# A change to a kernel

A Trainium2 kernel in Tile. Each change is traced through the code before it is run; then its result is given, and at the end why.

## The inputs

From the reference program:

~~~python
D_MODEL = 1024
BATCH = 1
SEQ = 512
DEPTH = 2
GRID_W = 64
CTX_LEN = 256
N_MIXERS = 3
EPS = 1e-6
POOL_WINDOWS = (2, 4, 8, 16)
POOL_GROUPS = 4
POOL_GW = D_MODEL // POOL_GROUPS
HEAD_DIM = 128
N_HEADS = D_MODEL // HEAD_DIM
N_KV_HEADS = N_HEADS // 2
QKV_WIDTH = (N_HEADS + 2 * N_KV_HEADS) * HEAD_DIM
ROPE_BASE = 10000.0
Q_BLOCK = 128
CHUNK = 128
GMLP_HALF = 2 * D_MODEL
GMLP_GROUPS = 8
GMLP_GW = GMLP_HALF // GMLP_GROUPS
D_FF = 4 * D_MODEL
kernel_name = "hybrid_pool_gqa_gmlp_dit_block"
_drawn_inputs = setup_inputs
def setup_inputs(seed: int = 0) -> dict:
    key = jax.random.key(seed)
    ks = jax.random.split(key, 24)
    f32 = jnp.float32
    D = D_MODEL
    nP, nA, nG = n_layers_of(0), n_layers_of(1), n_layers_of(2)
    def nrm(k, shape, s):
        return jax.random.normal(k, shape, f32) * s
    return {
        "x": nrm(ks[0], (BATCH, SEQ, D), 1.0),
        "c": nrm(ks[1], (BATCH, D), 1.0),
        "ctx": nrm(ks[2], (BATCH, CTX_LEN, D), 1.0),
        "c_ctx": nrm(ks[3], (D,), 1.0),
        "ada_w": nrm(ks[4], (DEPTH, D, 6 * D), 0.5 * D ** -0.5),
        "ada_b": nrm(ks[5], (DEPTH, 6 * D), 0.02),
        "norm_g": 1.0 + nrm(ks[6], (DEPTH, 2, D), 0.02),
        "mlp_w1": nrm(ks[7], (DEPTH, D, D_FF), D ** -0.5),
        "mlp_w2": nrm(ks[8], (DEPTH, D_FF, D), D_FF ** -0.5),
        "pool_w": nrm(ks[9], (nP, POOL_GROUPS, POOL_GW, POOL_GW), POOL_GW ** -0.5),
        "pool_scale": 1.0 + nrm(ks[10], (nP, D), 0.02),
        "attn_w_qkv": nrm(ks[11], (nA, D, QKV_WIDTH), D ** -0.5),
        "attn_w_o": nrm(ks[12], (nA, N_HEADS * HEAD_DIM, D), (N_HEADS * HEAD_DIM) ** -0.5),
        "attn_q_g": 1.0 + nrm(ks[13], (nA, HEAD_DIM), 0.02),
        "attn_k_g": 1.0 + nrm(ks[14], (nA, HEAD_DIM), 0.02),
        "gm_w_in": nrm(ks[15], (nG, D, 2 * GMLP_HALF), D ** -0.5),
        "gm_ln_g": 1.0 + nrm(ks[16], (nG, GMLP_HALF), 0.02),
        "gm_ln_b": nrm(ks[17], (nG, GMLP_HALF), 0.02),
        "gm_ws": nrm(ks[18], (nG, GMLP_GROUPS, CHUNK, CHUNK), CHUNK ** -0.5),
        "gm_bs": nrm(ks[19], (nG, GMLP_GROUPS, CHUNK), 0.02),
        "gm_w_out": nrm(ks[20], (nG, GMLP_HALF, D), GMLP_HALF ** -0.5),
        "final_g": 1.0 + nrm(ks[21], (D,), 0.02),
    }
def setup_inputs(seed=0):
    import zlib
    import numpy as np
    out = dict(_drawn_inputs(seed))
    spreads = {}
    factors = {'ctx': 5.938,
     'norm_g': 4.136,
     'pool_scale': 8.0,
     'attn_q_g': 26.809,
     'attn_k_g': 28.134,
     'final_g': 7.471}
    for name, (base, spread) in spreads.items():
        noise = np.random.default_rng([zlib.crc32(name.encode()), seed]).standard_normal(out[name].shape)
        drawn = base * np.exp(spread * noise) if base else spread * noise
        out[name] = __import__('jax').numpy.asarray(drawn.astype(out[name].dtype))
    for name, factor in factors.items():
        out[name] = (out[name] * factor).astype(out[name].dtype)
    return out
~~~

## The kernel

This version passes the check below. Lines that stand in the diff are not repeated here, as marked.

~~~python
import math
from contextlib import ExitStack
import concourse.bass as bass
import concourse.tile as tile
from concourse import mybir
from concourse._compat import with_exitstack
F32 = mybir.dt.float32
F32R = mybir.dt.float32r
AF = mybir.ActivationFunctionType
ALU = mybir.AluOpType
AX = mybir.AxisListType
P = 128
D = 1024
KT = D // P
SEQ = 512
CTX = 256
T = SEQ + CTX
FF = 4096
CH = 256
NCH = FF // CH
HD = 128
NH = 8
NKV = 4
EPS = 1e-6
WINDOWS = (2, 4, 8, 16)
PAD = 8
PADW = PAD + SEQ + PAD + CTX + PAD
LAT0 = PAD
CTX0 = PAD + SEQ + PAD
# ... lines 30 to 60 stand in the diff
        return new(aux, [P, 512], F32, "aux")
    def hilo(hi, lo, src, lo_eng=dve):
        act.activation(hi, src, AF.Copy)
        lo_eng.tensor_tensor(lo, src, hi.bitcast(F32), op=ALU.subtract)
    ident = const.tile([P, P], F32, tag="ident", name="ident")
    nc.sync.dma_start(ident, eye)
    pcol = const.tile([P, 8, KT], F32, tag="pcol", name="pcol")
# ... lines 68 to 76 stand in the diff
    nc.sync.dma_start(edges, edge)
    ones = const.tile([P, P], F32, tag="ones", name="ones")
    dve.memset(ones, 1.0)
    ones_r = const.tile([P, P], F32R, tag="ones_r", name="ones_r")
    act.activation(ones_r, ones, AF.Copy)
    neghalf = const.tile([P, 8], F32, tag="neghalf", name="neghalf")
    pool.memset(neghalf, -0.5)
    mod = [const.tile([P, 48, 2], F32, tag=f"mod{i}", name=f"mod{i}") for i in range(2)]
    am = [[const.tile([P, KT, 2], F32, tag=f"am{i}{j}", name=f"am{i}{j}") for j in range(2)] for i in range(2)]
    gp = const.tile([P, KT, 2], F32, tag="gp", name="gp")
    s_f = const.tile([P, KT, 4], F32, tag="s_f", name="s_f")
    cc = pcol[:, 6:8, :].rearrange("p s k -> p k s")
    th = new(sm, [P, KT, 2], F32, "sm16")
    act.activation(th, cc, AF.Tanh, scale=0.5)
    th2 = new(sm, [P, KT, 2], F32, "sm16")
# ... lines 92 to 101 stand in the diff
        raw = new(raws, [P, 1024], F32, "raw")
        nc.sync.dma_start(raw, src)
        hilo(t[:, 0], t[:, 1], raw, lo_eng)
        return t
    def a_scale(i, j, k0, k1):
        ns = 1 if i and j else 2
        g = pcol[:, 2 * i + j, k0:k1].unsqueeze(2).to_broadcast([P, k1 - k0, ns])
        s = (1 + 3 * j) * 8
        dve.scalar_tensor_tensor(am[i][j][:, k0:k1, :ns], mod[i][:, s + k0 : s + k1, :ns], 1.0, g, op0=ALU.add, op1=ALU.mult)
    def ada_done(i, b):
        k0 = 4 * (b % 2)
        if b // 2 in (1, 4):
            a_scale(i, b // 2 // 3, k0, k0 + 4)
        if i == 0 and b // 2 == 2:
            g = pcol[:, 4, k0 : k0 + 4].unsqueeze(2).to_broadcast([P, 4, 2])
            dve.tensor_tensor(gp[:, k0 : k0 + 4], mod[0][:, 16 + k0 : 20 + k0], g, op=ALU.mult)
    def ada0_block(b):
# ... lines 119 to 135 stand in the diff
        pt = ps_aux()
        for c in range(4):
            pe.transpose(pt[:, 4 * c : 4 * c + 4], row[:, c * P : c * P + P], ident[:4, :4])
        tmp = new(sm, [P, 4, 2], F32, "sm8")
        dve.tensor_reduce(tmp, pt[:, :16].rearrange("p (c s e) -> p c s e", c=4, s=2), axis=AX.X, op=ALU.add)
        bias = bcol[:, 0, 4 * b : 4 * b + 4].unsqueeze(2).to_broadcast([P, 4, 2])
        dve.tensor_tensor(mod[0][:, 4 * b : 4 * b + 4], tmp, bias, op=ALU.add)
# ... lines 143 to 155 stand in the diff
                        dve.tensor_scalar(acc[:, s], w, scal, None, op0=ALU.mult)
# ... lines 157 to 163 stand in the diff
            pe.matmul(ps, ones_r, r[:, 1], start=False, stop=True)
            dg = new(sc, [P, 4, P], F32, "sc")
            dve.tensor_tensor(dg, ps.rearrange("p (c q) -> p c q", c=4),
                              ident.unsqueeze(1).to_broadcast([P, 4, P]), op=ALU.mult)
            col = new(sm, [P, 4], F32, "sm8")
            dve.tensor_reduce(col, dg, axis=AX.X, op=ALU.add)
            dve.tensor_tensor(mod[1][:, 4 * b : 4 * b + 4, s], col, bcol[:, 1, 4 * b : 4 * b + 4], op=ALU.add)
        ada_done(1, b)
    def hs(k0, k1, c0, n):
# ... lines 173 to 179 stand in the diff
        for k in range(0, KT, w):
            dst = acc if k == 0 and w == 1 else new(rp, [P, w, n], F32, "r")
            act.activation(dst if w > 1 else (dst if dst is acc else dst[:, 0]), hs(k, k + w, c0, n) if w > 1 else hs(k, k + 1, c0, n)[:, 0], AF.Square)
            if w > 1:
                if k == 0:
                    dve.tensor_tensor(acc, dst[:, 0], dst[:, 1], op=ALU.add)
                else:
                    dve.tensor_tensor(acc, acc, dst[:, 0], op=ALU.add)
                    dve.tensor_tensor(acc, acc, dst[:, 1], op=ALU.add)
            elif k:
                dve.tensor_tensor(acc, acc, dst[:, 0], op=ALU.add)
        m = n // P
        ps = ps_aux()
        for i in range(m):
            pe.matmul(ps[:, i : i + 1], acc[:, i * P : i * P + P], ones[:, :1], start=True, stop=True)
        var = new(sm, [P, m], F32, "sm8")
        dve.tensor_scalar(var, ps[:, :m], 1.0 / D, EPS, op0=ALU.mult, op1=ALU.add)
        rr = new(sm, [P, m], F32, "sm8")
        pool.tensor_tensor(rr, var, neghalf[:, :m], op=ALU.pow)
        ps = ps_aux()
        for i in range(m):
            dg = new(sm, [P, P], F32, "dg")
# ... lines 202 to 217 stand in the diff
        dve.scalar_tensor_tensor(h, ps, gate[:, dt, s : s + 1], h, op0=ALU.mult, op1=ALU.add)
    def blocks_of(ranges):
        for c0, n in ranges:
            while n > 0:
# ... lines 222 to 246 stand in the diff
            for t in range(2):
                for wx in range(2):
                    lhs = ws[t][:, wx, dt * P : dt * P + P]
                    for ax in range(2 - wx):
                        for c0, n in blocks_of(ranges):
                            pe.matmul(ps[:, c0 : c0 + n], lhs, a[:, t, ax, c0 : c0 + n],
# ... lines 253 to 267 stand in the diff
                pa, pc = prev
                ws = [load_w(w2[i, 2 * pc + t]) for t in range(2)]
                if c < NCH:
                    m2_chunk(ws, pa, gate, [(0, total)])
                else:
                    for rng, after in last:
                        m2_chunk(ws, pa, gate, [rng])
# ... lines 275 to 294 stand in the diff
        for kk in range(2):
            k = 2 * g + kk
            for s, c0, n, p0 in segs:
                t = a[:, kk, p0 : p0 + n]
                dve.scalar_tensor_tensor(t, hs(k, k + 1, c0, n)[:, 0], am[0][0][:, k, s : s + 1], rb[:, c0 : c0 + n],
                                         op0=ALU.mult, op1=ALU.mult)
                act.activation(t, t, AF.Identity, bias=mod[0][:, k, s : s + 1])
        eng = pool if g == 3 else dve
        cur, free = a, [ping, buf[:, 1]]
        lo_, hi_ = 0, PADW
        for step in range(g + 1):
            nxt = free[step % 2]
            l, r = (1, 0) if step == 0 else (2 ** (step - 1), 2 ** (step - 1))
            lo_, hi_ = lo_ + l, hi_ - r
            eng.tensor_tensor(nxt[:, :, lo_:hi_], cur[:, :, lo_ - l : hi_ - l], cur[:, :, lo_ + r : hi_ + r], op=ALU.add)
            cur = nxt
        for s, c0, n, p0 in segs:
            for e in range(2):
                v = cur[:, :, p0 + e * (n - PAD) : p0 + e * (n - PAD) + PAD]
                pool.tensor_tensor(v, v, edges[:, g, e].unsqueeze(1).to_broadcast([P, 2, PAD]), op=ALU.mult)
# ... lines 315 to 321 stand in the diff
                for wx in range(2):
                    o = (g % 2) * 512 + kc * 256 + d * P
# ... lines 324 to 330 stand in the diff
    for b in (6, 8, 7, 9):
# ... lines 332 to 341 stand in the diff
            ada0_block(11)
# ... lines 343 to 485 stand in the diff
            for k in range(0, KT, 4):
                t = new(wp, [P, 4, n], F32, "w")
                for kk in range(4):
                    dve.scalar_tensor_tensor(t[:, kk], hs(k + kk, k + kk + 1, c0, n)[:, 0],
                                             pcol[:, 5, k + kk : k + kk + 1], rb[:, c0 : c0 + n],
# ... lines 491 to 498 stand in the diff
    return np.moveaxis(a.reshape(a.shape[:-1] + (a.shape[-1] // P, P)), -1, 0)
def arrays_of(inputs):
    import numpy as np
    x, ctx = np.asarray(inputs["x"])[0], np.asarray(inputs["ctx"])[0]
    xt = np.concatenate([x, ctx], 0).T.reshape(KT, P, T).transpose(1, 0, 2)
    ng = np.asarray(inputs["norm_g"])
    cols = np.stack([ng[0, 0], ng[0, 1], ng[1, 0], ng[1, 1], np.asarray(inputs["pool_scale"])[0],
                     np.asarray(inputs["final_g"]), np.asarray(inputs["c"])[0], np.asarray(inputs["c_ctx"])])
    adaw = np.asarray(inputs["ada_w"]).reshape(2, 4, 2, P, 12, 512).transpose(0, 4, 1, 3, 2, 5).reshape(2, 12, 4, P, 1024)
    w1 = np.asarray(inputs["mlp_w1"]).reshape(2, KT, P, FF // P, P).transpose(0, 3, 2, 1, 4).reshape(2, FF // P, P, D)
# ... lines 509 to 523 stand in the diff
    pos = np.arange(SEQ)
# ... lines 525 to 538 stand in the diff
    import concourse.bacc as bacc
    from concourse.bass_utils import run_bass_kernel_spmd
    nc = bacc.Bacc("TRN2", target_bir_lowering=False, num_devices=1)
    named, args = {}, []
    for i, a in enumerate(arrays_of(inputs)):
        named[f"in_{i}_dram"] = a
        args.append(nc.dram_tensor(f"in_{i}_dram", a.shape, F32, kind="ExternalInput").ap())
    args.append(nc.dram_tensor("out_0_dram", (P, KT, SEQ), F32, kind="ExternalOutput").ap())
    with tile.TileContext(nc) as tc:
        dit_block_kernel(tc, *args)
    r = run_bass_kernel_spmd(nc, [named], core_ids=[0])
    got = np.asarray(r.results[0]["out_0_dram"])
    return np.ascontiguousarray(got.transpose(2, 1, 0).reshape(1, SEQ, D))
~~~

## The check

Each version is built for the chip and then run in the instruction-level simulator with its race detector on. The run must end, and the outputs must be finite and agree with the reference within bounds. A version can fail by a data race, a semaphore race, a deadlock, NaN or inf, wrong values, a read of memory that it has not written, or a refusal by the build. The simulator fills memory that was never written with NaN and refuses most reads of bytes that still belong to an earlier tile. Tile gives a tile its slot at its first write; tiles of one tag take their slots in the order in which the code first writes them, while other ready work may be reordered; a deadlock over slots is found when the kernel is built. The race detector takes semaphore waits and drains, with what follows from them, as order. Queue order serves between TensorE's matmuls and transposes, except in the row-tile case below; on another engine it does not order a compute instruction's write after an earlier compute instruction's read, whatever the distance. It also counts as data races, when nothing orders them, two engines on one PSUM bank and 32-partition quadrant, reads included; two matmuls from different row tiles of one tiling mode into one bank and quadrant; and two Pool instructions in which different Q7 cores both read or both write the same 16 partitions, the cores being counted from each operand's start partition. A wait on an engine's compute instruction covers its earlier compute instructions. Most reads of SBUF or PSUM bytes last written under another tensor's name are refused, padding included.

## Change 1, to the kernel above

~~~diff
--- before.py
+++ after.py
@@ -30,31 +30,34 @@
 GRID_W = 64
 QKW = 3 * SEQ + CTX
 PASSES = ((0, 0), (0, 1), (1, 0))
-ADA_R = (0, 2, 3, 4, 6, 9, 10, 11)
+ADA_R = (0, 2, 1, 3, 10, 11)
 @with_exitstack
 def dit_block_kernel(ctx: ExitStack, tc: tile.TileContext, xT, cols, adab, adaw, w1, w2, wqkv, wo,
-                     poolw, gvec, rope, edge, eye, out):
+                     poolw, gvec, rope, edge, eye, perm, out):
     nc = tc.nc
     act, dve, pool, pe = nc.scalar, nc.vector, nc.gpsimd, nc.tensor
-    def sb(name, bufs):
-        return ctx.enter_context(tc.tile_pool(name=name, bufs=bufs))
-    const = sb("const", 1)
-    big = sb("big", 1)
-    wp = sb("wp", 4)
-    raws = sb("raws", 2)
-    ap_ = sb("ap", 2)
-    rp = sb("rp", 2)
-    qkp = sb("qkp", 2)
-    vp = sb("vp", 2)
-    op = sb("op", 2)
-    sc = sb("sc", 4)
-    sm = sb("sm", 4)
-    mm = ctx.enter_context(tc.tile_pool(name="mm", bufs=3, space=bass.MemoryType.PSUM))
-    aux = ctx.enter_context(tc.tile_pool(name="aux", bufs=2, space=bass.MemoryType.PSUM))
+    def sb(stack, name, bufs):
+        return stack.enter_context(tc.tile_pool(name=name, bufs=bufs))
+    def psum(stack, n_mm, n_aux):
+        return [stack.enter_context(tc.tile_pool(name=n, bufs=b, space=bass.MemoryType.PSUM))
+                for n, b in (("mm", n_mm), ("aux", n_aux))]
+    const = sb(ctx, "const", 1)
+    big = sb(ctx, "big", 1)
+    wp = sb(ctx, "wp", 4)
+    ap_ = sb(ctx, "ap", 2)
+    rp = sb(ctx, "rp", 2)
+    sc = sb(ctx, "sc", 4)
+    sm = sb(ctx, "sm", 4)
+    mc = sb(ctx, "mc", 2)
+    scope = ExitStack()
+    raws = sb(scope, "raws", 6)
+    pp = sb(scope, "pp", 1)
+    mm, aux = psum(scope, 3, 2)
     uid = [0]
-    def new(p, shape, dt, tag):
+    def new(p, shape, dt, tag, bufs=None):
         uid[0] += 1
-        return p.tile(shape, dt, tag=tag, name=f"{tag}{uid[0]}")
+        kw = {"bufs": bufs} if bufs else {}
+        return p.tile(shape, dt, tag=tag, name=f"{tag}{uid[0]}", **kw)
     def ps_mm():
         return new(mm, [P, 1024], F32, "mm")
     def ps_aux():
@@ -68,9 +71,6 @@
     nc.sync.dma_start(pcol, cols)
     h_lat = big.tile([P, KT, SEQ], F32, tag="h_lat", name="h_lat")
     h_ctx = big.tile([P, KT, CTX], F32, tag="h_ctx", name="h_ctx")
-    for k in range(0, KT, 4):
-        nc.sync.dma_start(h_lat[:, k : k + 4], xT[:, k : k + 4, :SEQ])
-        nc.sync.dma_start(h_ctx[:, k : k + 4], xT[:, k : k + 4, SEQ:])
     bcol = const.tile([P, 2, 48], F32, tag="bcol", name="bcol")
     nc.sync.dma_start(bcol, adab)
     edges = const.tile([P, 4, 2, PAD], F32, tag="edges", name="edges")
@@ -92,10 +92,10 @@
     dve.scalar_tensor_tensor(th2, th, 1.0, cc, op0=ALU.add, op1=ALU.mult)
     dve.memset(s_f, 0.0)
     dve.tensor_scalar(s_f[:, :, 0::2], th2, 0.5, None, op0=ALU.mult)
-    s_rt = new(op, [P, KT, P], F32R, "o")
-    s_z = new(op, [P, KT, P], F32, "o")
+    s_rt = new(pp, [P, KT, P], F32R, "s_rt")
+    s_z = new(sm, [P, P], F32, "dg")
     dve.memset(s_z, 0.0)
-    dve.tensor_copy(s_rt, s_z)
+    dve.tensor_copy(s_rt, s_z.unsqueeze(1).to_broadcast([P, KT, P]))
     hilo(s_rt[:, :, 0:4:2], s_rt[:, :, 1:4:2], s_f[:, :, 0::2])
     def load_w(src, lo_eng=dve):
         t = new(wp, [P, 2, 1024], F32R, "w")
@@ -119,17 +119,17 @@
         ps = ps_mm()
         if b in ADA_R:
             for u in range(4):
-                t = load_w(adaw[0, b, u], pool)
+                t = load_w(adaw[0, b, u])
                 for kk in range(2):
                     for x in range(2):
                         pe.matmul(ps[:, :512], s_rt[:, 2 * u + kk], t[:, x, kk * 512 : kk * 512 + 512],
                                   start=u + kk + x == 0, stop=u + kk + x == 5)
         else:
-            for u in range(2):
-                t = new(ap_, [P, 2, 1024], F32, "act")
-                nc.sync.dma_start(t, adaw[0, b, 2 * u : 2 * u + 2].rearrange("u p c -> p u c"))
-                for kk in range(4):
-                    pe.matmul(ps[:4, :512], s_f[:, 4 * u + kk], t[:, kk // 2, (kk % 2) * 512 : (kk % 2) * 512 + 512],
+            for u in range(4):
+                t = new(raws, [P, 1024], F32, "raw")
+                nc.sync.dma_start(t, adaw[0, b, u])
+                for kk in range(2):
+                    pe.matmul(ps[:4, :512], s_f[:, 2 * u + kk], t[:, kk * 512 : kk * 512 + 512],
                               start=u + kk == 0, stop=u + kk == 4)
         row = new(sc, [4, 512], F32, "sc")
         act.activation(row, ps[:4, :512], AF.Copy)
@@ -143,13 +143,13 @@
         ada_done(0, b)
     def ada1_block(b):
         streams = (0, 1) if b < 4 else (0,)
-        acc = new(vp, [P, 2, 512], F32, "v")
-        for u in range(2):
-            t = new(qkp, [P, 2, 1024], F32, "qk")
-            nc.sync.dma_start(t, adaw[1, b, 2 * u : 2 * u + 2].rearrange("u p c -> p u c"))
-            for kk in range(4):
-                w = t[:, kk // 2, (kk % 2) * 512 : (kk % 2) * 512 + 512]
-                kt = 4 * u + kk
+        acc = new(pp, [P, 2, 512], F32, "acc")
+        for u in range(4):
+            t = new(raws, [P, 1024], F32, "raw")
+            nc.sync.dma_start(t, adaw[1, b, u])
+            for kk in range(2):
+                w = t[:, kk * 512 : kk * 512 + 512]
+                kt = 2 * u + kk
                 for s in streams:
                     scal = s_f[:, kt, 2 * s : 2 * s + 1]
                     if kt == 0:
@@ -157,7 +157,7 @@
                     else:
                         dve.scalar_tensor_tensor(acc[:, s], w, scal, acc[:, s], op0=ALU.mult, op1=ALU.add)
         for s in streams:
-            r = new(op, [P, 2, 512], F32R, "o")
+            r = new(pp, [P, 2, 512], F32R, "acc_r")
             hilo(r[:, 0], r[:, 1], acc[:, s])
             ps = ps_aux()
             pe.matmul(ps, ones_r, r[:, 0], start=True, stop=False)
@@ -173,7 +173,15 @@
         if c0 < SEQ:
             return h_lat[:, k0:k1, c0 : c0 + n]
         return h_ctx[:, k0:k1, c0 - SEQ : c0 - SEQ + n]
-    rb = const.tile([P, T], F32, tag="rb", name="rb")
+    rb = pp.tile([P, T], F32, tag="rb", name="rb")
+    def new_m(name, ctx_too=True):
+        parts = [[big.tile([P, KT, SEQ], F32R, tag=t, name=f"{name}_{t}") for t in ("m_hi", "m_lo")]]
+        if ctx_too:
+            parts.append([mc.tile([P, KT, CTX], F32R, tag="mc", name=f"{name}_c{i}") for i in range(2)])
+        return parts
+    def ms(m, x, k, c0, n):
+        s = 0 if c0 < SEQ else 1
+        return m[s][x][:, k, c0 - s * SEQ : c0 - s * SEQ + n]
     def rstd(c0, n):
         acc = new(sc, [P, n], F32, "sc")
         w = 512 // n
@@ -202,16 +210,16 @@
             dve.tensor_scalar(dg, ident, rr[:, i : i + 1], None, op0=ALU.mult)
             pe.matmul(ps[:, i * P : i * P + P], ones, dg, start=True, stop=True)
         act.activation(rb[:, c0 : c0 + n], ps[:, :n], AF.Copy)
-    def modulated(i, j, c0, n, m_hi, m_lo):
+    def modulated(i, j, c0, n, m):
         s = 0 if c0 < SEQ else 1
         for k in range(KT):
             t = new(sc, [P, n], F32, "sc")
             dve.scalar_tensor_tensor(t, hs(k, k + 1, c0, n)[:, 0], am[i][j][:, k, s : s + 1], rb[:, c0 : c0 + n],
                                      op0=ALU.mult, op1=ALU.mult)
             b = mod[i][:, 24 * j + k, s : s + 1]
-            hi = m_hi[:, k, c0 : c0 + n]
+            hi = ms(m, 0, k, c0, n)
             act.activation(hi, t, AF.Identity, bias=b)
-            dve.scalar_tensor_tensor(m_lo[:, k, c0 : c0 + n], t, b, hi.bitcast(F32), op0=ALU.add, op1=ALU.subtract)
+            dve.scalar_tensor_tensor(ms(m, 1, k, c0, n), t, b, hi.bitcast(F32), op0=ALU.add, op1=ALU.subtract)
     def add_gated(dt, ps, gate, c0, n):
         s = 0 if c0 < SEQ else 1
         h = hs(dt, dt + 1, c0, n)[:, 0]
@@ -222,25 +230,25 @@
                 k = min(n, 512 - c0 % 512)
                 yield c0, k
                 c0, n = c0 + k, n - k
-    def m1_tile(w, t, a, m_hi, m_lo, groups):
-        ps = ps_mm()
+    def m1_chunk(ws, a, m, groups):
+        pss = [ps_mm() for _ in ws]
         for ranges in groups:
-            for k in range(KT):
-                for wx in range(2):
-                    lhs = w[:, wx, k * P : k * P + P]
-                    for ax in range(2 - wx):
-                        for c0, n in blocks_of(ranges):
-                            pe.matmul(ps[:, c0 : c0 + n], lhs, (m_hi, m_lo)[ax][:, k, c0 : c0 + n],
-                                      start=k + wx + ax == 0, stop=k == KT - 1 and wx == 1)
-        n0 = min(c for rs in groups for c, _ in rs)
-        n1 = max(c + n for rs in groups for c, n in rs)
-        r = new(rp, [P, T], F32, "r")
-        rr = r[:, n0:n1]
-        act.activation(rr, ps[:, n0:n1], AF.Relu)
-        hi = a[:, t, 0, n0:n1]
-        act.activation(hi, rr, AF.Square)
-        dve.tensor_tensor(rr, rr, rr, op=ALU.mult)
-        dve.tensor_tensor(a[:, t, 1, n0:n1], rr, hi.bitcast(F32), op=ALU.subtract)
+            for w, ps in zip(ws, pss):
+                for k in range(KT):
+                    for wx in range(2):
+                        lhs = w[:, wx, k * P : k * P + P]
+                        for ax in range(2 - wx):
+                            for c0, n in blocks_of(ranges):
+                                pe.matmul(ps[:, c0 : c0 + n], lhs, ms(m, ax, k, c0, n),
+                                          start=k + wx + ax == 0, stop=k == KT - 1 and wx == 1)
+        n = max(c + n for rs in groups for c, n in rs)
+        for t, ps in enumerate(pss):
+            r = new(rp, [P, T], F32, "r")[:, :n]
+            act.activation(r, ps[:, :n], AF.Relu)
+            hi = a[:, t, 0, :n]
+            act.activation(hi, r, AF.Square)
+            act.activation(r, r, AF.Square)
+            dve.tensor_tensor(a[:, t, 1, :n], r, hi.bitcast(F32), op=ALU.subtract)
     def m2_chunk(ws, a, gate, ranges):
         for dt in range(KT):
             ps = ps_mm()
@@ -253,15 +261,17 @@
                                       start=t + wx + ax == 0, stop=t == 1 and wx == 1)
             for c0, n in blocks_of(ranges):
                 add_gated(dt, ps[:, c0 : c0 + n], gate, c0, n)
-    def mlp(i, m_hi, m_lo, total, last, first=None, between=None):
+    def mlp(i, m, total, last, first=None, between=None):
         gate = mod[i][:, 40:48]
         prev = None
         for c in range(NCH + 1):
             if c < NCH:
                 a = new(ap_, [P, 2, 2, T], F32R, "act")
-                for t in range(2):
-                    w = load_w(w1[i, 2 * c + t])
-                    m1_tile(w, t, a, m_hi, m_lo, first if c == 0 and first else [[(0, total)]])
+                if c == 0 and first:
+                    m1_chunk([load_w(w1[i, t]) for t in range(2)], a, m, first)
+                else:
+                    for t in range(2):
+                        m1_chunk([load_w(w1[i, 2 * c + t])], a[:, t : t + 1], m, [[(0, total)]])
                 if between:
                     between(c)
             if prev is not None:
@@ -275,20 +285,24 @@
                         after()
             if c < NCH:
                 prev = (a, c)
-    m_hi = big.tile([P, KT, T], F32R, tag="m_hi", name="m_hi")
-    m_lo = big.tile([P, KT, T], F32R, tag="m_lo", name="m_lo")
-    for b in (0, 2, 1, 3):
+    m = new_m("p")
+    for b in (0, 2):
+        ada0_block(b)
+    for k in range(0, KT, 4):
+        nc.sync.dma_start(h_lat[:, k : k + 4], xT[:, k : k + 4, :SEQ])
+        nc.sync.dma_start(h_ctx[:, k : k + 4], xT[:, k : k + 4, SEQ:])
+    for b in (1, 3):
         ada0_block(b)
     rstd(0, SEQ)
     rstd(SEQ, CTX)
-    pws = [load_w(poolw[:, g * 1024 : g * 1024 + 1024], pool) for g in range(2)]
+    pws = [load_w(poolw[:, g * 1024 : g * 1024 + 1024]) for g in range(2)]
     for b in (4, 5):
         ada0_block(b)
     segs = ((0, 0, SEQ, LAT0), (1, SEQ, CTX, CTX0))
     for g in range(4):
         win = WINDOWS[g]
-        buf = new(qkp, [P, 2, 2, PADW], F32, "qk")
-        ping = new(vp, [P, 2, PADW], F32, "v")
+        buf = new(ap_, [P, 2, 2, PADW], F32, "act")
+        ping = new(pp, [P, 2, PADW], F32, "ping")
         a = buf[:, 0]
         for z in (0, PAD + SEQ, PADW - PAD):
             pool.memset(a[:, :, z : z + PAD], 0.0)
@@ -315,7 +329,7 @@
         for s, c0, n, p0 in segs:
             v = cur[:, :, p0 : p0 + n]
             dve.scalar_tensor_tensor(v, v, 1.0 / win, a[:, :, p0 : p0 + n], op0=ALU.mult, op1=ALU.subtract)
-            hilo(m_hi[:, 2 * g : 2 * g + 2, c0 : c0 + n], m_lo[:, 2 * g : 2 * g + 2, c0 : c0 + n], v)
+            hilo(ms(m, 0, slice(2 * g, 2 * g + 2), c0, n), ms(m, 1, slice(2 * g, 2 * g + 2), c0, n), v)
         for d in range(2):
             ps = ps_mm()
             for kc in range(2):
@@ -324,7 +338,7 @@
                     for ax in range(2 - wx):
                         for c0, n in blocks_of([(0, T)]):
                             pe.matmul(ps[:, c0 : c0 + n], pws[g // 2][:, wx, o : o + P],
-                                      (m_hi, m_lo)[ax][:, 2 * g + kc, c0 : c0 + n],
+                                      ms(m, ax, 2 * g + kc, c0, n),
                                       start=kc + wx + ax == 0, stop=kc == 1 and wx == 1)
             for s, c0, n, p0 in segs:
                 add_gated(2 * g + d, ps[:, c0 : c0 + n], gp, c0, n)
@@ -332,10 +346,9 @@
         ada0_block(b)
     rstd(SEQ, CTX)
     rstd(0, SEQ)
-    m_hi = big.tile([P, KT, T], F32R, tag="m_hi", name="m_hi1")
-    m_lo = big.tile([P, KT, T], F32R, tag="m_lo", name="m_lo1")
-    modulated(0, 1, 0, SEQ, m_hi, m_lo)
-    modulated(0, 1, SEQ, CTX, m_hi, m_lo)
+    m = new_m("m")
+    modulated(0, 1, 0, SEQ, m)
+    modulated(0, 1, SEQ, CTX, m)
     def between0(c):
         if c == 0:
             ada0_block(10)
@@ -343,143 +356,244 @@
         if 2 <= c < 14:
             ada1_block((0, 2, 1, 3, 4, 5, 6, 7, 8, 9, 10, 11)[c - 2])
     parts = {}
-    def pair(name, n):
+    def lazy_m(name, ctx_too):
         if name not in parts:
-            parts[name] = [big.tile([P, KT, n], F32R, tag=t, name=f"{name}_{t}") for t in ("m_hi", "m_lo")]
+            parts[name] = new_m(name, ctx_too)
         return parts[name]
     def to_attn(c0, n):
         def after():
             rstd(c0, n)
-            modulated(1, 0, c0, n, *pair("a", T))
+            modulated(1, 0, c0, n, lazy_m("a", True))
         return after
     last = [((SEQ, CTX), to_attn(SEQ, CTX)), ((0, 256), to_attn(0, 256)), ((256, 256), to_attn(256, 256))]
-    mlp(0, m_hi, m_lo, T, last, between=between0)
-    a_hi, a_lo = pair("a", T)
-    tabs = big.tile([P, 2, 2, 4, HD], F32, tag="h_ctx", name="tabs")
-    gv = new(sc, [P, 4, HD], F32, "sc")
+    mlp(0, m, T, last, between=between0)
+    am_ = lazy_m("a", True)
+    scope.close()
+    scope = ExitStack()
+    raws = sb(scope, "raws", 2)
+    vp = sb(scope, "vp", 1)
+    kp = sb(scope, "kp", 2)
+    op = sb(scope, "op", 2)
+    mm, aux = psum(scope, 2, 4)
+    tabs = big.tile([P, 3, SEQ], F32, tag="h_ctx", name="tabs")
+    nc.sync.dma_start(tabs[:, :2], rope)
+    cos, sin, rb = tabs[:, 0], tabs[:, 1], tabs[:, 2]
+    kc = vp.tile([P, NKV, CTX], F32, tag="kc", name="kc")
+    flip = const.tile([P, P], F32, tag="flip", name="flip")
+    nc.sync.dma_start(flip, perm)
+    gv = const.tile([P, 4], F32, tag="gv", name="gv")
     nc.sync.dma_start(gv, gvec)
-    for cs in range(2):
-        raw = new(rp, [P, 4, HD], F32, "r")
-        nc.sync.dma_start(raw, rope[:, cs])
-        for qk in range(2):
-            dve.tensor_tensor(tabs[:, cs, qk], raw, gv[:, 2 * qk + cs].unsqueeze(1).to_broadcast([P, 4, HD]), op=ALU.mult)
-    kg = const.tile([P, HD], F32, tag="kg", name="kg")
-    dve.tensor_copy(kg, gv[:, 2])
-    def project(g):
-        ws = [load_w(wqkv[g, u]) for u in range(4)]
-        qk = new(qkp, [P, 2, QKW], F32R, "qk")
-        v = new(vp, [P, 2, 6, HD], F32R, "v")
-        for tt in (4, 5, 0, 1, 2, 3):
-            lat = tt < 4
-            nh = 3 if lat else 1
-            w0, n = (0, 512) if lat else (256, 256)
+    scale = HD ** -0.5
+    v = vp.tile([P, 2, 6, NKV * HD], F32R, tag="v", name="v")
+    wv = []
+    def load_v():
+        wv.extend(load_w(wqkv[3 * NKV + u]) for u in range(4))
+    def project_v(tts):
+        for tt in tts:
             ps = ps_aux()
             for k in range(KT):
                 for ax in range(2):
-                    lhs = (a_hi, a_lo)[ax][:, k, tt * P : tt * P + P]
+                    lhs = ms(am_, ax, k, tt * P, P)
                     for wx in range(2 - ax):
-                        o = (k % 2) * 512 + w0
-                        pe.matmul(ps[:, :n], lhs, ws[k // 2][:, wx, o : o + n],
+                        o = (k % 2) * 512
+                        pe.matmul(ps, lhs, wv[k // 2][:, wx, o : o + 512],
                                   start=k + ax + wx == 0, stop=k == KT - 1 and ax == 1)
-            qs = new(sc, [P, 3, HD], F32, "sc")
-            act.activation(qs[:, :nh], ps[:, : nh * HD].rearrange("p (h d) -> p h d", h=nh), AF.Copy)
-            hilo(v[:, 0, tt], v[:, 1, tt], ps[:, nh * HD : nh * HD + HD])
-            ss = new(sm, [P, 3], F32, "sm8")
-            t1 = new(sc, [P, 3, HD], F32, "sc")
-            for i in range(nh):
-                act.activation(t1[:, i], qs[:, i], AF.Square, accum_out=ss[:, i : i + 1])
-            var = new(sm, [P, 3], F32, "sm8")
-            dve.tensor_scalar(var[:, :nh], ss[:, :nh], 1.0 / HD, EPS, op0=ALU.mult, op1=ALU.add)
-            rr = new(sm, [P, 3], F32, "sm8")
-            pool.tensor_tensor(rr[:, :nh], var[:, :nh], neghalf[:, :nh], op=ALU.pow)
-            if lat:
-                t2 = new(sc, [P, 3, HD], F32, "sc")
-                for i in range(3):
-                    tb = tabs[:, :, 0 if i < 2 else 1, tt]
-                    r = rr[:, i : i + 1]
-                    dve.scalar_tensor_tensor(t1[:, i], qs[:, i], r, tb[:, 0], op0=ALU.mult, op1=ALU.mult)
-                    x = qs[:, i].rearrange("p (b h e) -> p b h e", b=2, h=2)
-                    y = t2[:, i].rearrange("p (b h e) -> p b h e", b=2, h=2)
-                    z = tb[:, 1].rearrange("p (b h e) -> p b h e", b=2, h=2)
-                    for hf in range(2):
-                        dve.scalar_tensor_tensor(y[:, :, hf], x[:, :, 1 - hf], r, z[:, :, hf], op0=ALU.mult, op1=ALU.mult)
-                dve.tensor_tensor(t1, t1, t2, op=ALU.add)
-            else:
-                dve.scalar_tensor_tensor(t1[:, 0], qs[:, 0], rr[:, :1], kg, op0=ALU.mult, op1=ALU.mult)
+            hilo(v[:, 0, tt], v[:, 1, tt], ps)
+    def rstd_cols(sq, n, ss, o):
+        for i in range(n):
+            pe.matmul(ss[:, o + i : o + i + 1], sq[:, i * P : i * P + P], ones[:, :1], start=True, stop=True)
+    def inv_rms(ss, n):
+        var = new(sm, [P, n], F32, "sm8")
+        dve.tensor_scalar(var, ss[:, :n], 1.0 / HD, EPS, op0=ALU.mult, op1=ALU.add)
+        rr = new(sm, [P, n], F32, "rr", 4)
+        pool.tensor_tensor(rr, var, neghalf[:, :n], op=ALU.pow)
+        return rr
+    def roped(x, ps, g):
+        t1 = new(sc, [P, SEQ], F32, "sc")
+        dve.scalar_tensor_tensor(t1, x, gv[:, g : g + 1], cos, op0=ALU.mult, op1=ALU.mult)
+        dve.scalar_tensor_tensor(x, ps, gv[:, g + 1 : g + 2], sin, op0=ALU.mult, op1=ALU.mult)
+        dve.tensor_tensor(t1, t1, x, op=ALU.add)
+        return t1
+    def project(w, ps, c0, n):
+        for k in range(KT):
+            for wx in range(2):
+                for ax in range(2 - wx):
+                    pe.matmul(ps[:, :n], w[:, wx, k * P : k * P + P], ms(am_, ax, k, c0, n),
+                              start=k + wx + ax == 0, stop=k == KT - 1 and wx == 1)
+    def q_steps(g, j, got):
+        w = load_w(wqkv[3 * g + j])
+        ps = ps_aux()
+        project(w, ps, 0, SEQ)
+        x = new(sc, [P, SEQ], F32, "sc")
+        act.activation(x, ps, AF.Copy)
+        sq = new(sc, [P, SEQ], F32, "sc")
+        act.activation(sq, ps, AF.Square)
+        yield
+        ps = ps_aux()
+        pe.matmul(ps, flip, x, start=True, stop=True)
+        ss = ps_aux()
+        rstd_cols(sq, 4, ss, 0)
+        t = roped(x, ps, 0)
+        rr = inv_rms(ss, 4)
+        if "q" not in got:
+            got["q"] = new(mc, [P, 2, 2, SEQ], F32R, "mc")
+        q = got["q"][:, j]
+        hilo(q[:, 0], q[:, 1], t)
+        sr = new(sm, [P, 2, 4], F32, "sr", 4)
+        dve.tensor_scalar(sr[:, 0], rr, scale, None, op0=ALU.mult)
+        dve.tensor_scalar(sr[:, 1], rr, -scale, None, op0=ALU.mult)
+        got[j] = (q, sr)
+    def spread(rr, n):
+        pr = ps_aux()
+        for i in range(n // P):
+            dg = new(sm, [P, P], F32, "dg")
+            dve.tensor_scalar(dg, ident, rr[:, i : i + 1], None, op0=ALU.mult)
+            pe.matmul(pr[:, i * P : i * P + P], ones, dg, start=True, stop=True)
+        return pr
+    def project_kc(g):
+        w = load_w(wqkv[3 * g + 2])
+        ps = ps_aux()
+        project(w, ps, SEQ, CTX)
+        x = new(sc, [P, 2, CTX], F32, "sc")
+        act.activation(x[:, 0], ps[:, :CTX], AF.Copy)
+        act.activation(x[:, 1], ps[:, :CTX], AF.Square)
+        yield
+        ss = ps_aux()
+        rstd_cols(x[:, 1], 2, ss, 0)
+        rr = inv_rms(ss, 2)
+        yield
+        pr = spread(rr, CTX)
+        dve.scalar_tensor_tensor(kc[:, g], x[:, 0], gv[:, 2:3], pr[:, :CTX], op0=ALU.mult, op1=ALU.mult)
+    def k_steps(g, got):
+        w = load_w(wqkv[3 * g + 2])
+        pl = ps_aux()
+        project(w, pl, 0, SEQ)
+        x = new(sc, [P, SEQ], F32, "sc")
+        act.activation(x, pl, AF.Copy)
+        sq = new(sc, [P, SEQ], F32, "sc")
+        act.activation(sq, pl, AF.Square)
+        yield
+        ps = ps_aux()
+        pe.matmul(ps, flip, x, start=True, stop=True)
+        ss = ps_aux()
+        rstd_cols(sq, 4, ss, 0)
+        t = roped(x, ps, 2)
+        rr = inv_rms(ss, 4)
+        yield
+        k = new(kp, [P, 2, T], F32R, "k")
+        hilo(k[:, 0, SEQ:], k[:, 1, SEQ:], kc[:, g])
+        pr = spread(rr, SEQ)
+        dve.tensor_tensor(t, t, pr, op=ALU.mult)
+        hilo(k[:, 0, :SEQ], k[:, 1, :SEQ], t)
+        got["k"] = k
+    def scores(g, i, got, st):
+        half, j, qq = i // 4, i // 2 % 2, i % 2
+        qt = 2 * half + qq
+        (q, sr), k = got[j], got["k"]
+        ps = ps_mm()
+        for n, (qx, kx) in enumerate(PASSES):
+            lhs = q[:, qx, qt * P : qt * P + P]
+            pe.matmul(ps[:, :SEQ], lhs, k[:, kx, :SEQ], start=n == 0, stop=n == 2)
+            pe.matmul(ps[:, SEQ:T], lhs, k[:, kx, SEQ:], start=n == 0, stop=n == 2)
+        mx = new(sm, [P, 1], F32, "mx")
+        dve.tensor_reduce(mx, ps[:, :T], axis=AX.X, op=ALU.max)
+        nb = new(sm, [P, 1], F32, "nb")
+        dve.tensor_tensor(nb, mx, sr[:, 1, qt : qt + 1], op=ALU.mult)
+        pr = new(rp, [P, T], F32, "r")
+        rs = new(sm, [P, 1], F32, "rs")
+        act.activation(pr, ps[:, :T], AF.Exp, scale=sr[:, 0, qt : qt + 1], bias=nb, accum_out=rs)
+        ri = new(sm, [P, 1], F32, "ri")
+        dve.reciprocal(ri, rs)
+        dve.tensor_scalar(pr, pr, ri, None, op0=ALU.mult)
+        st[i] = pr
+    def turn(g, i, st):
+        if i % 2 == 0:
+            st["pT"] = new(ap_, [P, 2, 6, 256], F32R, "act")
+        pT, pr, qq = st["pT"], st.pop(i), i % 2
+        for b in range(2):
             pt = ps_aux()
-            for i in range(nh):
-                pe.transpose(pt[:, i * P : i * P + P], t1[:, i], ident)
-            if lat:
-                src = pt[:, : 3 * P].rearrange("p (h d) -> p h d", h=3)
-                hi, lo = (qk[:, x, : 3 * SEQ].rearrange("p (h t) -> p h t", h=3)[:, :, tt * P : tt * P + P] for x in range(2))
-            else:
-                src = pt[:, :P]
-                hi, lo = (qk[:, x, 3 * SEQ + (tt - 4) * P : 3 * SEQ + (tt - 3) * P] for x in range(2))
-            hilo(hi, lo, src)
-        return qk, v
-    scale = HD ** -0.5
-    def attend(g, qk, v, ranges, after):
-        wos = [load_w(wo[2 * g + j]) for j in range(2)]
-        os_ = [new(op, [P, 2, SEQ], F32R, "o") for _ in range(2)]
-        k_lat = [qk[:, x, 2 * SEQ : 3 * SEQ] for x in range(2)]
-        k_ctx = [qk[:, x, 3 * SEQ :] for x in range(2)]
-        done = 0
-        for half in range(2):
+            for k in range(3):
+                o = (3 * b + k) * P
+                pe.transpose(pt[:, k * P : k * P + P], pr[:, o : o + P], ident)
+            hi, lo = (pT[:, x, 3 * b : 3 * b + 3, qq * P : qq * P + P] for x in range(2))
+            hilo(hi, lo, pt[:, : 3 * P].rearrange("p (k q) -> p k q", k=3))
+    def values(g, i, st):
+        j = i // 2 % 2
+        if j == 0:
+            st["o"] = new(op, [P, 2, 2, 256], F32R, "o")
+        o, pT = st["o"], st["pT"]
+        po = ps_aux()
+        for k in range(6):
+            for vx in range(2):
+                for px in range(2 - vx):
+                    pe.matmul(po[:, :256], v[:, vx, k, g * HD : g * HD + HD], pT[:, px, k],
+                              start=k + vx + px == 0, stop=k == 5 and vx == 1)
+        hilo(o[:, 0, j], o[:, 1, j], po[:, :256])
+    def out_steps(g, half, o, wos, after):
+        c0 = half * 256
+        for dt in range(KT):
+            ps = ps_aux()
             for j in range(2):
-                pT = new(ap_, [P, 2, 6, 256], F32R, "act")
-                for qq in range(2):
-                    qt = 2 * half + qq
-                    ps = ps_mm()
-                    for n, (qx, kx) in enumerate(PASSES):
-                        lhs = qk[:, qx, j * SEQ + qt * P : j * SEQ + qt * P + P]
-                        pe.matmul(ps[:, :SEQ], lhs, k_lat[kx], start=n == 0, stop=n == 2)
-                        pe.matmul(ps[:, SEQ:T], lhs, k_ctx[kx], start=n == 0, stop=n == 2)
-                    mx = new(sm, [P, 1], F32, "sm8")
-                    dve.tensor_reduce(mx, ps[:, :T], axis=AX.X, op=ALU.max)
-                    nb = new(sm, [P, 1], F32, "sm8")
-                    dve.tensor_scalar(nb, mx, -scale, None, op0=ALU.mult)
-                    pr = new(rp, [P, T], F32, "r")
-                    rs = new(sm, [P, 1], F32, "sm8")
-                    act.activation(pr, ps[:, :T], AF.Exp, scale=scale, bias=nb, accum_out=rs)
-                    ri = new(sm, [P, 1], F32, "sm8")
-                    dve.reciprocal(ri, rs)
-                    dve.tensor_scalar(pr, pr, ri, None, op0=ALU.mult)
-                    pt = ps_mm()
-                    for k in range(6):
-                        pe.transpose(pt[:, k * P : k * P + P], pr[:, k * P : k * P + P], ident)
-                    hilo(pT[:, 0, :, qq * P : qq * P + P], pT[:, 1, :, qq * P : qq * P + P],
-                         pt[:, :T].rearrange("p (k q) -> p k q", k=6))
-                po = ps_aux()
-                for k in range(6):
-                    for vx in range(2):
-                        for px in range(2 - vx):
-                            pe.matmul(po[:, :256], v[:, vx, k], pT[:, px, k], start=k + vx + px == 0,
-                                      stop=k == 5 and vx == 1)
-                cs = slice(half * 256, half * 256 + 256)
-                hilo(os_[j][:, 0, cs], os_[j][:, 1, cs], po[:, :256])
-            while done < len(ranges) and sum(ranges[done]) <= 256 * (half + 1):
-                c0, n = ranges[done]
-                for dt in range(KT):
-                    ps = ps_aux()
-                    for j in range(2):
-                        for wx in range(2):
-                            for ax in range(2 - wx):
-                                pe.matmul(ps[:, :n], wos[j][:, wx, dt * P : dt * P + P], os_[j][:, ax, c0 : c0 + n],
-                                          start=j + wx + ax == 0, stop=j == 1 and wx == 1)
-                    add_gated(dt, ps[:, :n], mod[1][:, 16:24], c0, n)
-                after(c0, n)
-                done += 1
+                for wx in range(2):
+                    for ax in range(2 - wx):
+                        pe.matmul(ps[:, :256], wos[j][:, wx, dt * P : dt * P + P], o[:, ax, j],
+                                  start=j + wx + ax == 0, stop=j == 1 and wx == 1)
+            add_gated(dt, ps[:, :256], mod[1][:, 16:24], c0, 256)
+            if dt % 3 == 2:
+                yield
+        after(c0, 256)
     def to_mlp(c0, n):
         rstd(c0, n)
-        modulated(1, 1, c0, n, *pair("m", SEQ))
-    nxt = project(0)
+        modulated(1, 1, c0, n, lazy_m("m2", False))
+    def run(steps):
+        for _ in steps:
+            pass
+    def step(steps):
+        while steps:
+            try:
+                next(steps[0])
+                return
+            except StopIteration:
+                steps.pop(0)
+    kcs = [project_kc(g) for g in range(NKV)]
+    for _ in range(3):
+        for x in kcs:
+            next(x, None)
+    load_v()
+    project_v((4, 5, 0, 1, 2, 3))
+    got = {}
+    run(k_steps(0, got))
+    run(q_steps(0, 0, got))
+    run(q_steps(0, 1, got))
+    st, late = {}, []
+    scores(0, 0, got, st)
     for g in range(NKV):
-        cur = nxt
+        nxt, fill = {}, []
         if g + 1 < NKV:
-            nxt = project(g + 1)
-            attend(g, *cur, [(0, SEQ)], lambda c0, n: None)
-        else:
-            attend(g, *cur, [(0, 256), (256, 256)], to_mlp)
+            fill = [k_steps(g + 1, nxt), q_steps(g + 1, 0, nxt), q_steps(g + 1, 1, nxt)]
+        for i in range(8):
+            if i < 7:
+                scores(g, i + 1, got, st)
+            elif g + 1 < NKV:
+                while fill:
+                    step(fill)
+                scores(g + 1, 0, nxt, st)
+            step(late)
+            step(fill)
+            if i == 1:
+                wos = [load_w(wo[2 * g + j]) for j in range(2)]
+            turn(g, i, st)
+            if i % 2:
+                values(g, i, st)
+            if i % 4 == 3:
+                late.append(out_steps(g, i // 4, st["o"], wos, to_mlp if g == NKV - 1 else lambda c0, n: None))
+        got = nxt
+    while late:
+        step(late)
+    scope.close()
+    scope = ExitStack()
+    raws = sb(scope, "raws", 6)
+    mm, aux = psum(scope, 3, 2)
     def finish(c0, n):
         def after():
             rstd(c0, n)
@@ -491,8 +605,9 @@
                                              op0=ALU.mult, op1=ALU.mult)
                 nc.sync.dma_start(out[:, k : k + 4, c0 : c0 + n], t)
         return after
-    mlp(1, *pair("m", SEQ), SEQ, [((0, 256), finish(0, 256)), ((256, 256), finish(256, 256))],
+    mlp(1, lazy_m("m2", False), SEQ, [((0, 256), finish(0, 256)), ((256, 256), finish(256, 256))],
         first=[[(0, 256)], [(256, 256)]])
+    scope.close()
 def _col(a):
     import numpy as np
     a = np.asarray(a)
@@ -509,15 +624,19 @@
     w2 = np.asarray(inputs["mlp_w2"]).reshape(2, FF // P, P, D)
     wq = np.asarray(inputs["attn_w_qkv"])[0]
     q, k, v = wq[:, :D], wq[:, D : D + NKV * HD], wq[:, D + NKV * HD :]
-    wg = np.stack([np.concatenate([q[:, g * 256 : g * 256 + 256], k[:, g * HD : g * HD + HD], v[:, g * HD : g * HD + HD]], 1)
-                   for g in range(NKV)])
-    wg = wg.reshape(NKV, 4, 2, P, 512).transpose(0, 1, 3, 2, 4).reshape(NKV, 4, P, 1024)
+    units = []
+    for g in range(NKV):
+        for w in (q[:, 2 * g * HD : (2 * g + 1) * HD], q[:, (2 * g + 1) * HD : (2 * g + 2) * HD], k[:, g * HD : g * HD + HD]):
+            units.append(w.reshape(KT, P, HD).transpose(1, 0, 2).reshape(P, D))
+    for u in range(4):
+        units.append(v[u * 256 : u * 256 + 256].reshape(2, P, 512).transpose(1, 0, 2).reshape(P, D))
+    wg = np.stack(units)
     wo = np.asarray(inputs["attn_w_o"])[0].reshape(NH, HD, D)
     pw = np.asarray(inputs["pool_w"])[0].reshape(4, 2, P, 256).transpose(2, 0, 1, 3).reshape(P, 2048)
     qg, kg = np.asarray(inputs["attn_q_g"])[0], np.asarray(inputs["attn_k_g"])[0]
     def swap(g):
         return g.reshape(2, 2, 32)[:, ::-1].reshape(HD)
-    gvec = np.broadcast_to(np.stack([qg, swap(qg), kg, swap(kg)]), (P, 4, HD))
+    gvec = np.stack([qg, swap(qg), kg, swap(kg)], 1)
     half = HD // 2
     f = np.float32
     inv = np.power(f(10000.0), -np.arange(0, half, 2, dtype=f) / f(half), dtype=f)
@@ -525,14 +644,16 @@
     ang = [(pos // GRID_W).astype(f)[:, None] * inv, (pos % GRID_W).astype(f)[:, None] * inv]
     cos = np.concatenate([np.cos(a) for a in ang for _ in range(2)], 1)
     sin = np.concatenate([s * np.sin(a) for a in ang for s in (f(-1), f(1))], 1)
-    rope = np.stack([cos, sin]).reshape(2, 4, P, HD).transpose(2, 0, 1, 3)
+    rope = np.stack([cos.T, sin.T], 1)
+    perm = np.zeros((P, P), f)
+    perm[np.arange(P), swap(np.arange(P))] = 1
     edge = np.ones((4, 2, PAD), f)
     for g, w in enumerate(WINDOWS):
         for i in range(PAD):
             edge[g, 0, i] = w / min(w, i + w // 2)
             edge[g, 1, i] = w / min(w, PAD - i + w // 2)
     edge = np.broadcast_to(edge, (P, 4, 2, PAD))
-    got = [xt, _col(cols), _col(inputs["ada_b"]), adaw, w1, w2, wg, wo, pw, gvec, rope, edge, np.eye(P, dtype=f)]
+    got = [xt, _col(cols), _col(inputs["ada_b"]), adaw, w1, w2, wg, wo, pw, gvec, rope, edge, np.eye(P, dtype=f), perm]
     return [np.ascontiguousarray(a, dtype=f) for a in got]
 def kernel(**inputs):
     import numpy as np
~~~

### Trace

1. Hunks in order.
   - `ADA_R` and the signature change, with a new input `perm`. Pools are regrouped: `mc` is 2 slots; `raws`, `pp` and the PSUM pools sit in a `scope`; `new` takes `bufs`.
   - The h loads move later. `s_rt` goes to `pp`, and `s_z` becomes a `dg` tile.
   - `ada0_block`/`ada1_block` stream 4 KiB `raw` tiles, with `acc` and `acc_r` in `pp`.
   - `rb` goes to `pp`. `new_m`/`ms` split the activations into lat (`m_hi`, `m_lo`) and ctx (`mc`).
   - `modulated`, `m1_chunk` and `mlp` follow `ms`. The pool mixer uses `act` and `ping` tiles.
   - Attention is rewritten as the generators `project_kc`, `k_steps`, `q_steps`, `out_steps` and the plain functions `scores`, `turn`, `values`. PSUM is 2 mm + 4 aux, and `late` and `fill` interleave the work.
   - A third scope serves the last MLP. The host arrays change: per-head weight units, gvec columns, transposed rope, `perm`.

2. PSUM banks. An `mm` tile is 4 KiB, two banks. Scope 1: 3*2 + 2 = 8. Scope 2: 2*2 + 4 = 8. Scope 3 equals scope 1. All fit.

3. SBUF in scope 2, bytes per partition.
   - const 4224; big 16384*3 + 8192 = 57344; wp 32768; ap 2*12672 = 25344.
   - rp 6144; sc 8192; sm 256+128+2048+128+128+512 = 3200; mc 16384. Running total: 153600.
   - raws 8192, vp 4096+24576, kp 12288, op 8192 add 57344.
   - Sum 210944, against about 208 KiB. It fits by about 1,900.
   - Scope 1 adds 24576 + 4096+4096+4096+3072+6336 = 46272, for 199872.

4. Do the rebound names hold their data? `tabs` takes tag `h_ctx` (6144 of 8192 bytes). The last read of `h_ctx` is `modulated(1, 0, SEQ, ...)`, traced inside `mlp(0, ...)`. The new `rb = tabs[:, 2]` is written by `rstd` before `modulated` reads it, and the closures see the rebinding.

5. `mc` slots. `p`, `m` and `a` each take two tiles. `got["q"]` then takes one slot per g. `a`'s ctx tiles are last read by `project_kc` and `project_v` with tt 4, 5, before q(0) is written. q(2) is written during g=1, after `scores(0, 7)` has read q(0). No cycle there. The `m_hi` tile of `a` is last read by `q_steps(3, 1)` during g=2, and `m2` is first written in g=3, so that order is fine too.

6. `sc` and `rr` across yields. Four `project_kc` generators hold four `x` tiles, all four `sc` slots. Their remaining stages allocate only `sm8`, `rr` (`"rr", 4`) and `dg`, so the third stage reads and frees `x`. In the main loop `fill` advances one generator at a time, which holds at most `x`, `sq` and `t1`.

7. Operands of the new instructions. `roped` has one PSUM input per DVE instruction. `pe.matmul(ps, flip, x)` is F32 by F32 in one bank. GpSimd `pow` reads only `var` and `neghalf`, both SBUF. Nothing here is illegal.

8. `rp` tag "r", two slots: who holds them when `step(late)` runs? In iteration i the order is `scores(g, i + 1, got, st)`, `step(late)`, `step(fill)`, `turn(g, i, st)`. After the scores call, `pr(i)` and `pr(i+1)` are both alive. `pr(i)` is last read by the transposes in `turn`. For the score loop alone two slots suffice: `pr(i+2)` is written in the next iteration, after `turn(i)`.

9. Does `step(late)` ever allocate "r"? `out_steps` yields after dt 2 and dt 5; its third resume does dt 6, 7 and then `after(c0, 256)`. For g < 3, `after` is an empty lambda. For g = 3 it is `to_mlp`, which calls `rstd(0, 256)`. There `w = 512 // n` is 2, so at k=0 the condition `k == 0 and w == 1` is false and `dst = new(rp, [P, 2, 256], F32, "r")`. Yes, four times.

10. Timing for g=3. At i=0, 1, 2 the leftover second half of g=2 is finished. At i=3 the list is empty for `step(late)`, and the generator for half 0 is appended at the end of that iteration. At i=4 it does dt 0-2, at i=5 dt 3-5. At i=6, `scores(3, 7)` is issued first, then dt 6, 7 and `to_mlp(0, 256)`, and only then `turn(3, 6)`. The two "r" slots hold `pr(6)` and `pr(7)`, so the Square of `rstd` needs a slot that only `turn(3, 6)` can free.

11. Could the scheduler run `turn(3, 6)` first, as other ready work? Its first instruction is `pe.transpose(pt[...], pr[...], ident)`, the first write of an `aux` tile. `rstd` also takes aux tiles: `ps = ps_aux()`, first written by `pe.matmul(ps[:, i : i + 1], acc[...], ones[:, :1])`. In code order that first write comes before `turn(3, 6)`'s, and tiles of one tag are first written in that order. The `rstd` matmul reads `acc`, which at k=0 is `dst[:, 0] + dst[:, 1]` of the "r" tile still lacking a slot.

12. The ring therefore closes: "r" of `rstd` waits for the release of `pr(6)`; that waits for the transposes of turn 6; those wait for their `aux` tile behind the `aux` tile of `rstd`; that waits for `acc`, hence for "r". `pr(7)` offers no way out, since its reader `turn(3, 7)` comes still later in the aux order. Four aux slots do not help, because the order blocks here, not the count.

13. Was this present before? The old `attend` called `after(c0, n)` only after both heads' transposes of the half had read their `pr` tiles, so both "r" slots could drain. The new interleaving creates the hold.

14. Remaining places. `m1_chunk` with two weights holds 2 of 3 mm tiles and drains them. `acc` and `acc_r` with one slot serialise but free themselves. In the tail `while late`, turn 7 is done, so `rstd(256, 256)` has its slots.

15. Weighing: no space or operand fault was found, and one slot cycle holds on every schedule, as it depends on code order and the count of "r" slots. It should be met when the kernel is built, before any value is computed. The forecast is a deadlock over the "r" and "aux" slots at g=3, i=6.

Verdict before the run: it deadlocks (chance of passing: 5 in 100).

### Result

The version deadlocked.

~~~text
DeadlockException: Deadlock detected!
Tile r1321_8548 (needed by I-8549, InstActivation from kernel.py::190) is waiting for a slot of tag 'r' of pool 'rp' (bufs=2); all of that tag's slots are held by r1302_8450, r1315_8525.
If the tiles on a line above must be live at the same time, raise bufs= for their tag or give some of them another tag.
  line 668, in kernel: with tile.TileContext(nc) as tc:
~~~

## Trying a fix

Step 12 found this ring. The message's `r1321_8548`, an activation at kernel.py line 190, is the Square tile of `rstd`; `r1302_8450` and `r1315_8525` are `pr(6)` and `pr(7)`. `rstd` must take its squares outside `rp`; `sc` has four slots and needs no more space.

~~~diff
--- before.py
+++ after.py
@@ -187,5 +187,5 @@
         w = 512 // n
         for k in range(0, KT, w):
-            dst = acc if k == 0 and w == 1 else new(rp, [P, w, n], F32, "r")
+            dst = acc if k == 0 and w == 1 else new(sc, [P, w, n], F32, "sc")
             act.activation(dst if w > 1 else (dst if dst is acc else dst[:, 0]), hs(k, k + w, c0, n) if w > 1 else hs(k, k + 1, c0, n)[:, 0], AF.Square)
             if w > 1:
~~~

The square is 2048 bytes, the size of an `sc` slot, so the 210944 bytes stand. At g=3, i=6 `fill` is empty, and `rstd` holds only `acc` and rotating squares; its aux tiles can then drain before `turn(3, 6)`. Keeping `step(late)` before `step(fill)` also leaves the release of the old `wos` before the next weight load. The new risk is `sc` order elsewhere, but its users there are transient. Values and races of the rewritten attention remain untested. Chance of passing: 80 in 100.

The patched version passed the check.

The pass confirms that taking the square tile out of `rp` breaks the ring. It cures the fault and keeps the interleaving. It gives up separate slots for squares and `acc`, which now share four. A third "r" slot of 3072 bytes would not fit in the about 1,900 left. "its users there are transient" is too broad: `project_kc`, `k_steps` and `q_steps` hold `sc` tiles across a yield, though no `rstd` runs then. The patched version was not run on a chip.

## Why change 1 failed

The rule that decides is the stated order of first writes within a tag. It puts the `aux` tile of `rstd` ahead of those of turn 6, so the only instructions that could free an "r" slot stand behind the one that lacks it.

The old `attend` had the same `rstd` lines. It called `after(c0, n)` once the transposes of that half had been issued, so nothing held "r" across the call.

On a chip. The build stops while the instructions are being ordered, so no program exists and nothing reaches a chip.

The trace in hindsight. The forecast of the trace was right and by the right cause. Steps 8 to 12 decided it, and the tile names confirm step 10's iteration; the very first of step 9's four allocations blocks.

Step 6 is false in "allocate only `sm8`, `rr` (`"rr", 4`) and `dg`": `project_kc` also takes `ss = ps_aux()` and `pr = ps_aux()` there. The step's conclusion about `sc` stands. Step 7 overstates "one PSUM input per DVE instruction": of the three in `roped`, only the second reads PSUM, so it is at most one, and its conclusion stands. The recounted sums hold: 210944 bytes in scope 2, 199872 in scope 1, eight PSUM banks.

The message shows the "r" wait but not the `aux` link. The trace named no second fault, and the pass of the patched version shows none behind the first.

To carry over. When a helper is moved into an interleaved step between a producer and its consumer, list every tag the helper allocates and count the tiles of that tag already live. Where the helper can find no free slot, check whether the consumer that would free one must itself wait for the helper, through the first-write order of a tag or through data.
